# A change to a kernel

A Trainium2 kernel in Tile. Each change is traced through the code before it is run; then its result is given, and at the end why.

## The inputs

From the reference program:

~~~python
D_MODEL = 1024
BATCH = 1
SEQ = 512
DEPTH = 2
N_POOL_LAYERS = DEPTH // 2
N_ATTN_LAYERS = DEPTH - N_POOL_LAYERS
POOL_WINDOWS = (2, 4, 8, 16)
N_POOL_GROUPS = len(POOL_WINDOWS)
POOL_GROUP_DIM = D_MODEL // N_POOL_GROUPS
BRANCHES = ((128, 1), (512, 4), (2048, 16))
N_BRANCHES = len(BRANCHES)
HEAD_DIM = 64
N_HEADS = D_MODEL // HEAD_DIM
D_ATTN = N_HEADS * HEAD_DIM
ATTN_BLOCK = 128
D_FF = 2816
CONV_WIDTH = 3
EPS = 1e-6
ADA_SCALE = 0.5
GRID_W = 64
CTX_LEN = 256
N_HEADS_A = 4
DH_A = 64
DV_A = 2 * DH_A
WIDTH_A = N_HEADS_A * DV_A
N_HEADS_B = 4
DK_B = 64
DV_B = 64
WIDTH_BK = N_HEADS_B * DK_B
WIDTH_B = N_HEADS_B * DV_B
FN_GROUPS = 4
FN_GROUP_DIM = 64
WIDTH_C = FN_GROUPS * FN_GROUP_DIM
MIX_WIDTH = WIDTH_A + WIDTH_B + WIDTH_C
PROJ_SIZES = (WIDTH_A, WIDTH_A, WIDTH_A, WIDTH_BK, WIDTH_BK, WIDTH_BK, WIDTH_B, WIDTH_B, WIDTH_C)
PROJ_WIDTH = 3 * WIDTH_A + 3 * WIDTH_BK + 2 * WIDTH_B + WIDTH_C
CONV_W = 3
Q_BLOCK = 128
CHUNK = 64
ROPE_BASE = 10000.0
def setup_inputs(seed=0):
    out = dict(first_inputs(seed))
    for name, value in second_inputs(seed + 1).items():
        if name != "x":
            out[name + "_2"] = value
    return out
def setup_inputs(seed=0):
    import zlib
    import numpy as np
    out = dict(_drawn_inputs(seed))
    spreads = {}
    factors = {'norm1_g': 3.443,
     'kv_norm_g': 6.249,
     'kv_ada_b': 8.0,
     'ffn_conv_b': 8.0,
     'norm1_w_2': 2.738,
     'lam_qk_2': 3.605,
     'subln_w_2': 4.532,
     'hgrn_norm_w_2': 8.0,
     'conv_b_2': 6.706,
     'norm2_w_2': 4.69}
    for name, (base, spread) in spreads.items():
        noise = np.random.default_rng([zlib.crc32(name.encode()), seed]).standard_normal(out[name].shape)
        drawn = base * np.exp(spread * noise) if base else spread * noise
        out[name] = __import__('jax').numpy.asarray(drawn.astype(out[name].dtype))
    for name, factor in factors.items():
        out[name] = (out[name] * factor).astype(out[name].dtype)
    return out
~~~

## The kernel

This version passes the check below. Parts that the changes do not touch are left out, as marked.

~~~python
import math
from contextlib import ExitStack, nullcontext
from itertools import zip_longest
import numpy as np
import concourse.bass as bass
import concourse.tile as tile
from concourse import mybir
from concourse._compat import with_exitstack
F32 = mybir.dt.float32
F32R = mybir.dt.float32r
U8 = mybir.dt.uint8
AF = mybir.ActivationFunctionType
ALU = mybir.AluOpType
AX = mybir.AxisListType.X
PSUM = bass.MemoryType.PSUM
P = 128
D = 1024
DT = D // P
L = 512
LC = 256
FF = 2816
JT = FF // P
EPS = 1e-6
EXP_LN = "natural_log_exp_and_others"
NX = 2
LEVELS = (64, 32, 16, 8, 4, 2, 1)
def _cols(v):
    v = np.asarray(v)
    return v.reshape(-1, P).T
def _stationary(w):
    k, n = w.shape
    return np.ascontiguousarray(
        w.reshape(k // P, P, n // P, P).transpose(2, 1, 0, 3).reshape(n // P, P, k)
    )
def _moving(w, width):
    k, n = w.shape
    return np.ascontiguousarray(
        w.reshape(k // P, P, n // width, width).transpose(2, 1, 0, 3)
        .reshape(n // width, P, k // P * width)
    )
def _rows(w):
    return np.ascontiguousarray(w.T).reshape(-1, P, w.shape[0])
def _slopes(n):
    def pow2(m):
        start = 2.0 ** (-(2.0 ** -(math.log2(m) - 3)))
        return [start ** (i + 1) for i in range(m)]
    if math.log2(n).is_integer():
        s = pow2(n)
    else:
        c = 2 ** math.floor(math.log2(n))
        s = pow2(c) + pow2(2 * c)[0::2][: n - c]
    return -np.sort(-np.asarray(s, dtype=np.float32))
def _bias_tables():
    sl = _slopes(48).reshape(3, 16)
    neg = np.float32(-1e30)
    pos = np.arange(128)
    t_nat = 4 * (pos % 32) + pos // 32
    da = (t_nat[:, None] + 128) - np.arange(256)[None]
    j = np.arange(128)
    dj = j[:, None] - j[None]
    out = np.empty((16, 128, 2, 256), np.float32)
    for h in range(16):
        out[h, :, 0] = np.where((da >= 0) & (da <= 128), -sl[0, h] * da.astype(np.float32), neg)
        out[h, :, 1, :128] = np.where(dj >= 0, -sl[1, h] * (4 * dj).astype(np.float32), neg)
        ok = (dj >= 0) & (dj % 4 == 0)
        out[h, :, 1, 128:] = np.where(ok, -sl[2, h] * (4 * dj).astype(np.float32), neg)
    return out.reshape(16, 128, 512)
def _rope_tables():
    inv = np.float32(10000.0) ** (-np.arange(0, 32, 2, dtype=np.float32) / np.float32(32))
    t = np.arange(L)
    ar = (t // 64).astype(np.float32)[:, None] * inv
    ac = (t % 64).astype(np.float32)[:, None] * inv
    ang = np.concatenate([ar, ar, ac, ac], axis=-1).T
    ang = np.concatenate([ang, ang], axis=0)
    sign = np.where(np.arange(P) % 32 < 16, -1.0, 1.0).astype(np.float32)[:, None]
    return np.cos(ang).astype(np.float32), (np.sin(ang) * sign).astype(np.float32)
def _dft(n):
    i = np.arange(n)
    ang = 2.0 * np.pi * ((i[:, None] * i[None]) % n) / n
    return np.cos(ang), np.sin(ang)
def _dft_tables():
    cl, s_l = _dft(L)
    lat = np.concatenate([_moving(cl, L), _moving(s_l, L)], axis=0)
    cc, sc = _dft(LC)
    ctx = np.concatenate([_moving(cc, LC), _moving(sc, LC)], axis=2)
    c6, s6 = _dft(64)
    blk = np.zeros((P, 4, P))
    for s, n in ((0, L), (1, LC)):
        f = 1.0 / math.sqrt(n * 64)
        for b in (0, 64):
            blk[b:b + 64, 2 * s, b:b + 64] = c6 * f
            blk[b:b + 64, 2 * s + 1, b:b + 64] = -s6 * f
    return (lat.astype(np.float32), ctx[0].astype(np.float32),
            blk.reshape(P, 4 * P).astype(np.float32))
def _level_masks():
    i = np.arange(P)
    out = [np.eye(P)]
    for h in LEVELS[1:]:
        same = (i[:, None] // (2 * h)) == (i[None] // (2 * h))
        out.append(same & ((i[:, None] // h) != (i[None] // h)))
    return np.ascontiguousarray(np.stack(out, axis=1).astype(np.float32).reshape(P, 7 * P))
class Vecs:
    def __init__(self):
        self.at, self.parts, self.n = {}, [], 0
    def add(self, name, v):
        c = _cols(v)
        self.at[name] = (self.n, c.shape[1])
        self.parts.append(c)
        self.n += c.shape[1]
    def array(self):
        return np.ascontiguousarray(np.concatenate(self.parts, axis=1).astype(np.float32))
def _pack(i):
    i = {k: np.asarray(v) for k, v in i.items()}
    v = Vecs()
    v.add("eps", np.full(P, EPS, np.float32))
    v.add("one", np.ones(P, np.float32))
    v.add("ada_b", i["ada_b"])
    v.add("kv_ada_b", i["kv_ada_b"])
    v.add("b_ada_2", i["b_ada_2"])
    for n in ("norm1_g", "norm2_g", "kv_norm_g", "final_g", "norm1_w_2", "norm2_w_2", "final_norm_w_2",
              "pool_scale", "ffn_conv_w", "ffn_conv_b", "conv_w_2", "conv_b_2", "subln_w_2", "lb_param_2"):
        v.add(n, i[n])
    v.add("hgrn", np.concatenate([i["hgrn_norm_w_2"]] * 2, axis=1))
    a = {"vecs": v.array()}
    a["x"] = np.ascontiguousarray(i["x"][0].T.reshape(DT, P, L))
    a["ctx"] = np.ascontiguousarray(i["ctx_2"][0].T.reshape(DT, P, LC))
    a["c"] = np.ascontiguousarray(np.broadcast_to(i["c"].reshape(1, D), (P, D)))
    a["c2"] = np.stack([i["c_2"].reshape(D), i["c_ctx_2"].reshape(D)])
    a["lam"] = np.ascontiguousarray(np.broadcast_to(i["lam_qk_2"].reshape(1, -1), (P, 512)))
    a["ada0"] = _rows(i["ada_w"][0])
    a["ada1"] = _rows(i["ada_w"][1])
# ... lines 132 to 134 left out
    a["pin"] = _stationary(i["pool_w_in"][0])
    a["pgrp"] = np.concatenate([_stationary(i["pool_w_grp"][0][g]) for g in range(4)], axis=0)
    a["pout"] = _stationary(i["pool_w_out"][0])
    wkv = i["w_kv"].reshape(D, 2, 3, D)
    a["wk"] = _stationary(wkv[:, 0].reshape(D, 3 * D))
    a["wv"] = _stationary(wkv[:, 1].reshape(D, 3 * D))
    a["wq"] = _stationary(i["attn_w_q"][0])
    a["wo"] = _stationary(i["attn_w_o"][0])
    for l in range(2):
        a[f"up{l}"] = _stationary(i["ffn_w_up"][l])
        a[f"down{l}"] = _stationary(i["ffn_w_down"][l])
        w = i["w_in_2"][l]
        st = np.concatenate([w[:, 0:1024], w[:, 1536:2304], w[:, 2560:2816]], axis=1)
        a[f"in{l}"] = _stationary(st)
        a[f"inv{l}"] = _moving(np.concatenate([w[:, 2304:2560], w[:, 2816:3072], w[:, 1024:1536]], axis=1), 256)
        a[f"fnet{l}"] = _stationary(i["w_fnet_2"][l])
        a[f"out{l}"] = _stationary(i["w_out_2"][l])
# ... lines 152 to 155 left out
    a["dftl"], a["dftc"], a["dftb"] = _dft_tables()
    a["lmask"] = _level_masks()
    cnt = np.ones((4, 16), np.float32)
    for g, w in enumerate((2, 4, 8, 16)):
        cnt[g, :w] = np.float32(w) / np.arange(1, w + 1, dtype=np.float32)
    a["cnt"] = np.ascontiguousarray(np.broadcast_to(cnt.reshape(1, 64), (P, 64)))
    bd = np.kron(np.eye(2), np.ones((64, 64)))
# ... lines 163 to 165 left out
class Kern:
    def __init__(self, ctx, tc, aps, at, out):
        self.tc, self.nc, self.a, self.at, self.out = tc, tc.nc, aps, at, out
        nc = self.nc
        pool = lambda name, bufs, **k: ctx.enter_context(tc.tile_pool(name=name, bufs=bufs, reuse_waits="tile", **k))
        self.cst = pool("cst", 1)
        self.wp = pool("wp", 3)
        self.wk = pool("wk", 2)
        self.psum = None
        self.bg, self.bg_rate, self.bg_due = [], 0.0, 0.0
        self.last_silu = self.hold = None
        c = self.cst
        nv = aps["vecs"].shape[1]
        self.vecs = c.tile([P, nv], F32, name="vecs")
        nc.sync.dma_start(self.vecs, aps["vecs"])
        mats = c.tile([P, 2 * P], F32, name="mats")
        nc.sync.dma_start(mats, aps["mats"])
        self.ident = mats[:, 0:P]
        self.bdmask = mats[:, P:2 * P]
        self.ones, self.bones = (c.tile([P, P], F32R, name=n) for n in ("ones", "bones"))
        nc.vector.tensor_scalar(self.ones, self.ident, 0.0, 1.0, op0=ALU.mult, op1=ALU.add)
        nc.vector.tensor_copy(self.bones, self.bdmask)
    def v(self, name, j=None, n=1):
        o, m = self.at[name]
        if j is None:
            return self.vecs[:, o:o + m]
        return self.vecs[:, o + j:o + j + n]
    def behind(self):
        return nullcontext() if self.hold is None else self.tc.issue_after(self.hold.ins)
    def exp_tables(self):
        if self.last_silu is not None:
            with self.tc.issue_after(self.last_silu.ins):
                self.nc.scalar.preload_act_table_set(EXP_LN)
            self.last_silu = None
    def banks(self, **sizes):
        if self.psum:
            self.psum[0].__exit__(None, None, None)
        cm = self.tc.tile_pool(name="ps", bufs=1, reuse_waits="tile", space=PSUM)
        self.psum = cm, cm.__enter__(), sizes
    def bank(self, name="pa", tag="a"):
        _, pool, sizes = self.psum
        n, m = sizes[tag]
        return pool.tile([P, 512 * m], F32, tag=tag, name=name, bufs=n)
    def wprep(self, src, pool=None, eng=None, bufs=2):
        nc = self.nc
        self.run_bg()
        r = self.wp.tile([P, 1024], F32, tag="wr", name="wr", bufs=2)
# ... lines 213 to 217 left out
        if pool is None:
            hi = self.wp.tile([P, 1024], F32R, tag="wh", name="wh")
            lo = self.wp.tile([P, 1024], F32R, tag="wl", name="wl")
        else:
            hi, lo = (pool.tile([P, 1024], F32R, tag=t, name=t, bufs=bufs) for t in ("wxh", "wxl"))
# ... lines 223 to 225 left out
    def mm3(self, ps, whi, wlo, hhi, hlo, first, last):
        mm = self.nc.tensor.matmul
        mm(ps, whi, hhi, start=first, stop=False)
        mm(ps, whi, hlo, start=False, stop=False)
        mm(ps, wlo, hhi, start=False, stop=last)
    def acc(self, ps, W, H, cols, ks=None):
        n = len(H)
        for k in range(n) if ks is None else ks:
            self.mm3(ps, *stationary(W, k), H[k][0][:, cols], H[k][1][:, cols], k == 0, k == n - 1)
    def split(self, src, hi, lo):
        self.nc.scalar.activation(hi, src, AF.Copy)
        self.nc.vector.tensor_tensor(lo, src, hi, op=ALU.subtract)
    def gemv_chunk(self, w, chunk, jobs):
        nc = self.nc
        for t in range(4 * chunk, 4 * chunk + 4):
            r = self.gp.tile([P, D], F32, tag="ada", name="ada", bufs=3)
            nc.sync.dma_start(r, w[t])
            for q, (cond, _, mod) in enumerate(jobs):
                o = r if q == len(jobs) - 1 else self.gp.tile([P, D], F32, tag="adao", name="adao", bufs=1)
# ... lines 245 to 251 left out
    def pace(self, jobs, calls, start=0):
        self.bg = jobs
        self.bg_rate = 4.0 * len(jobs) / calls
        self.bg_due = -start * self.bg_rate
    def run_bg(self, all=False):
        self.bg_due += self.bg_rate
        while self.bg and (all or self.bg_due >= 1.0):
            self.bg_due -= 1.0
            with self.tc.high_priority(-100):
                done = next(self.bg[0], self) is self
            if done:
                self.bg.pop(0)
    def gain(self, name, g, sc):
        t = self.cst.tile([P, sc.shape[-1]], F32, name=name)
        self.nc.vector.scalar_tensor_tensor(t, sc, 1.0, g, op0=ALU.add, op1=ALU.mult)
        return t
    def stat_new(self, n):
        return self.wk.tile([P, 256], F32, tag=f"st{n}", name=f"st{n}", bufs=1)
    def stat_add(self, a, src, first, eng=None, scale=1.0):
        nc = self.nc
        if first:
            nc.scalar.activation(a, src, AF.Square, scale=scale)
        else:
            t = self.wk.tile([P, 256], F32, tag="sq", name="sq")
            nc.scalar.activation(t, src, AF.Square, scale=scale)
            (eng or nc.vector).tensor_tensor(a, a, t, op=ALU.add)
    def sums(self, a, ones, n, ps=None):
        nc = self.nc
        hi = self.wk.tile([P, n], F32R, tag=f"rhi{n}", name="rhi", bufs=1)
        lo = self.wk.tile([P, n], F32R, tag=f"rlo{n}", name="rlo", bufs=1)
        self.split(a, hi, lo)
        if ps is None:
            ps = self.bank("prs", "s")[:, :n]
        nc.tensor.matmul(ps, ones, hi, start=True, stop=False)
        self.last_sum = nc.tensor.matmul(ps, ones, lo, start=False, stop=True)
        return ps
    def rstd(self, a, ones, dim, n, out=None, plus=None, ps=None):
# ... lines 289 to 291 left out
        v = self.wk.tile([P, n], F32, tag=f"rv{n}", name="rv", bufs=1)
        y = self.wk.tile([P, n], F32, tag=f"ry{n}", name="ry", bufs=1)
        r = self.wk.tile([P, n], F32, tag="rstd", name="rstd") if out is None else out
# ... lines 295 to 305 left out
    def modulate(self, src, A, B, rstd, hi, lo):
        nc = self.nc
        n = src.shape[-1]
        t = self.wk.tile([P, 256], F32, tag="mt", name="mt", bufs=3)[:, :n]
        nc.vector.scalar_tensor_tensor(t, src, A, rstd, op0=ALU.mult, op1=ALU.mult)
        nc.scalar.activation(hi, t, AF.Identity, bias=B)
        self.last_lo = nc.vector.scalar_tensor_tensor(lo, t, B, hi, op0=ALU.add, op1=ALU.subtract)
    def resid(self, x, ps, gate):
        self.nc.vector.scalar_tensor_tensor(x, ps, gate, x, op0=ALU.mult, op1=ALU.add)
def hl(pool, name, n, tag=None, bufs=1):
    if not isinstance(tag, tuple):
        tag = ((tag or name) + "h", (tag or name) + "l")
    return tuple(pool.tile([P, n], F32R, tag=t, name=f"{name}{q}", bufs=bufs) for t, q in zip(tag, "hl"))
def both(pool, name, n, tag=None, skip=48):
    t = pool.tile([P, 2 * n + (64 if skip else 0)], F32R, tag=tag or name, name=name, bufs=1)
    return t[:, skip:skip + n], t[:, skip + n:skip + 2 * n]
class Seg:
    def __init__(self, n):
        self.n = n
        self.groups = [(s, 256) for s in range(0, n, 256)]
        self.x = self.H = None
    def new_h(self, pool):
        if self.n == 256:
            pool.tile([P, 48], F32, tag="hpad", name="hpad")
        self.H = [hl(pool, f"h{k}_{self.n}", self.n) for k in range(DT)]
        if self.n == 256:
            pool.tile([P, 16], F32, tag="hpad2", name="hpad2")
def stationary(w, k):
    return w[0][:, k * P:(k + 1) * P], w[1][:, k * P:(k + 1) * P]
def final_part(K, segs, tail, wsrc, Hs, gates, done, more=None):
    stats, sums, started = {}, {}, set()
    early = getattr(done, "sums", None)
    due = min(10, tail * len(Hs[0]) - 1)
    def add(seg, s, m, n):
        xs = seg.x[n][:, s:s + m]
        K.stat_add(stats[seg, s][0], xs, n == 0)
        if more:
            K.stat_add(stats[seg, s][1], xs, n == 0, None, more[1](n))
    for seg in segs:
        for s, m in seg.groups:
            if done:
                stats[seg, s] = [K.stat_new(f"{seg.n}_{s}")]
                if more:
                    stats[seg, s].append(more[0].tile([P, 256], F32, name=f"more{s}"))
# ... lines 350 to 358 left out
    if tail:
        nk = len(Hs[0])
        each = max(8 // nk, 1)
        W = {}
# ... lines 363 to 381 left out
def lead_in(K, segs, outs, wsrcs, Hs, shared=False):
    W = [s if isinstance(s, tuple) else K.wprep(s) for s in wsrcs]
    for si, (seg, H) in enumerate(zip(segs, Hs)):
        for s, m in seg.groups:
            cs = slice(s, s + m)
            jobs = [(k, w, o) for k in range(DT) for w, o in zip(W, outs)]
            if shared and seg.n == 256:
                jobs = [(k, w, o) for w, o in zip(W, outs) for k in range(DT)]
            for k, w, o in jobs:
                K.mm3(o[si][:, cs], *stationary(w, k), H[k][0][:, cs], H[k][1][:, cs], k == 0, k == DT - 1)
def ffn(K, pool, segs, up, down, taps, conv, gates, stages, ring, tail, done, more=None):
    nc = K.nc
    G = {}
    Hs = [seg.H for seg in segs]
    def evac(j, outs):
        G[j] = [hl(pool, f"g{j % ring}_{seg.n}", seg.n) if seg.n == L else both(pool, f"g{j % ring}_{seg.n}", seg.n)
                for seg in segs]
        for seg, (pa, pv), (hi, lo) in zip(segs, outs, G[j]):
            n = seg.n
            ca = pool.tile([P, n], F32, tag=f"ca{n}", name="ca", bufs=2)
# ... lines 402 to 408 left out
            else:
                other = cv = pool.tile([P, n], F32, tag=f"cv{n}", name="cv", bufs=2)
# ... lines 411 to 448 left out
def pool_mixer(K, pool, seg, lead, gates, done):
    nc = K.nc
    a = K.a
    cnt = pool.tile([P, 64], F32, name="cnt", bufs=1)
    nc.sync.dma_start(cnt, a["cnt"])
    H = seg.H
# ... lines 455 to 463 left out
    def project(g):
        ps = K.bank("pi", "b")
        for t in range(2):
            W = K.wprep(a["pin"][2 * g + t])
            K.acc(ps[:, 512 * t:512 * t + 512], W, H, slice(0, L))
        return [ps[:, 512 * t:512 * t + 512] for t in range(2)]
    def pooling(g, pss):
        w = (2, 4, 8, 16)[g]
        pooled = []
        for t in range(2):
            bufs = []
            for q in range(3):
                u = pool.tile([P, 16 + L], F32, tag=f"u{q}", name=f"u{q}", bufs=2)
# ... lines 477 to 493 left out
    def mix(g, pooled):
        for t in range(2):
            n = 2 * g + t
            W = K.wprep(a["pgrp"][n])
            ps = K.bank("pg")
            K.acc(ps, W, pooled, slice(0, L))
            hi, lo = hl(pool, f"mx{n}", L)
            sc = K.v("pool_scale", n)
            nc.scalar.activation(hi, ps, AF.Copy, scale=sc)
            nc.vector.scalar_tensor_tensor(lo, ps, sc, hi, op0=ALU.mult, op1=ALU.subtract)
            mixed[n] = (hi, lo)
# ... lines 505 to 516 left out
def dilated_attention(K, pool, HK, seg, gates, done):
    nc = K.nc
    a = K.a
    H = seg.H
    def by_residue(t):
        return t.rearrange("p (j r) -> p r j", r=4)
    def halves(t):
        return t.rearrange("p (i r j) -> p i r j", i=4, r=4)
    def project(p):
# ... lines 526 to 533 left out
        def to_tokens(b):
            pt = K.bank("pv").rearrange("p (u n) -> p u n", u=4)
            for u in range(4):
                nc.tensor.transpose(pt[:, u], v[b][:, u], K.ident)
            nc.scalar.activation(v[b], pt, AF.Copy)
        for kind, b in jobs:
            if (kind, b) in pre:
                ps = pre[(kind, b)]
            else:
                W = K.wprep(a["w" + kind][b * 8 + p])
# ... lines 544 to 549 left out
            t = pool.tile([P, L], F32, tag=f"{kind}{b}", name=f"{kind}{b}", bufs=2)
# ... lines 551 to 563 left out
    def attend(p, q, k, v):
        nm = pool.tile([P, 2, 2, 4], F32, tag="nm", name="nm", bufs=2)
        den = pool.tile([P, 2, 2, 4], F32, tag="den", name="den", bufs=2)
        biases, probs = [], []
        for hh in range(2):
            biases.append(pool.tile([P, 2, 256], F32, tag="bias", name="bias", bufs=2))
            nc.sync.dma_start(biases[hh].rearrange("p a b -> p (a b)"), a["bias"][2 * p + hh])
            probs.append(pool.tile([P, 8, 256], F32, tag="pr", name="pr", bufs=2))
        for kind in range(2):
            S = [K.bank("ps", "b").rearrange("p (u c) -> p u c", u=4) for _ in range(2)]
# ... lines 574 to 590 left out
        other = pool.tile([P, 2, 2, 4], F32, tag="other", name="other", bufs=2)
# ... lines 592 to 595 left out
        m = pool.tile([P, 2, 4], F32, tag="mj", name="mj", bufs=2)
        e = pool.tile([P, 2, 2, 4], F32, tag="ej", name="ej", bufs=2)
        tot = pool.tile([P, 2, 2, 4], F32, tag="tot", name="tot", bufs=2)
# ... lines 599 to 608 left out
        cb = pool.tile([P, 2, 4], F32, tag="cb", name="cb", bufs=2)
# ... lines 610 to 612 left out
        O = K.bank("po", "s")
        started = [False, False]
        for kind in range(2):
            for u0 in (0, 2):
                ps = K.bank("pt", "b").rearrange("p (u c h n) -> p u c h n", u=2, c=2, h=2)
                pt = pool.tile([P, 2, 2, 2, P], F32, tag="pt", name="pt", bufs=2)
# ... lines 619 to 632 left out
                for u in (u0, u0 + 1):
                    for c in range(int(kind == 0 and u == 0), 2):
                        for hh in range(2):
                            rows = slice(64 * hh, 64 * hh + 64)
                            if kind == 0:
                                vv = v[0][:, u - 1 + c, rows]
                                o = O[rows].rearrange("p (r j) -> p r j", r=4)[:, :, 32 * u:32 * u + 32]
                            else:
                                vv = v[1 + c][:, u, rows]
                                o = O[rows, 128 * u:128 * u + 128]
                            nc.tensor.matmul(o, vv, pt[:, u - u0, c, hh], start=not started[hh],
                                             stop=(kind == 1 and u == 3 and c == 1))
                            started[hh] = True
        if p < 6:
            hi, lo = hl(pool, f"o{p % 2}", L)
# ... lines 648 to 651 left out
    def out_part(first, n, outs, done):
        final_part(K, [seg], 8 if done else 0, lambda t: a["wo"][t][:, first * P:(first + n) * P], [outs], gates, done)
    cur = project(0)
    outs = []
# ... lines 656 to 664 left out
class Mixer:
    def __init__(self, K, seg, li, is_ctx, pool, keep):
        self.K, self.nc, self.seg, self.n, self.li = K, K.nc, seg, seg.n, li
        self.is_ctx, self.pool, self.qpool, self.keep = is_ctx, pool, pool, keep
        self.nb = seg.n // P
        self.only_state = is_ctx and li == 1
        self.q, self.k, self.hg = {}, {}, {}
        nc = K.nc
        self.va = self.cos = None
    def values_pool(self, pool):
        self.kvpool = pool
        if not self.is_ctx:
            nc = self.nc
            self.cos = pool.tile([P, L], F32, name="cos")
            self.sin = pool.tile([P, L], F32, name="sin")
            nc.sync.dma_start(self.cos, self.K.a["cos"])
            nc.sync.dma_start(self.sin, self.K.a["sin"])
        self.va = pool.tile([P, self.nb, 512], F32, name=f"va{self.n}")
        if self.is_ctx:
            self.keep["va"] = self.va
    def out(self, name, pool=None):
        return (pool or self.pool).tile([P, self.n], F32, tag=name, name=name, bufs=1)
    def begin(self, tmp, other=None):
        K, li, nc, seg = self.K, self.li, self.nc, self.seg
        a = K.a
        self.tmp = tmp
        self.cat = {}
        if other:
            self.lmask = other.lmask
            if li == 1:
                self.ln0, self.lb = other.ln0, other.lb
        else:
            self.lmask = self.pool.tile([P, 7, P], U8, name="lmask")
            flat = self.lmask.rearrange("p a b -> p (a b)")
            for c in (slice(0, 448), slice(448, 896)):
                raw = tmp.tile([P, L], F32, tag="gu", name="lmraw", bufs=2)
                nc.sync.dma_start(raw[:, :448], a["lmask"][:, c])
                nc.gpsimd.tensor_copy(flat[:, c], raw[:, :448])
            if li == 1:
                self.bound_logs()
        self.ih = self.pool.tile([P, self.nb, 256], F32, tag="ih", name="ih", bufs=1)
    @staticmethod
    def lead(mixers, order, pool, own):
        K, li = mixers[0].K, mixers[0].li
        ws = [K.wprep(K.a[f"in{li}"][n], *((pool, None, own) if i < own else ())) for i, n in enumerate(order)]
        for m in mixers:
# ... lines 711 to 713 left out
            else:
                outs = [[K.bank("pj")] for _ in range(2)]
                if len(ws) > 2:
                    b = K.bank("pj", "b")
                    outs += [[b[:, 512 * i:512 * i + 512]] for i in range(len(ws) - 2)]
            lead_in(K, [m.seg], outs, ws, [m.seg.H], shared=True)
            for n, o in zip(order, outs):
                m.evac(n, o[0])
    @staticmethod
    def project_all(mixers, order):
        K, li = mixers[0].K, mixers[0].li
        a = K.a
        for n in order:
            if isinstance(n, int):
                W = K.wprep(a[f"in{li}"][n])
# ... lines 729 to 734 left out
            W = [K.wprep(src[:, h * 1024:(h + 1) * 1024]) for h in range(2)]
            for m in mixers:
                m.moving(n, W)
    def project(self, order):
        Mixer.project_all([self], order)
    def moving(self, n, W):
        K, nc, seg = self.K, self.nc, self.seg
        if n == "uf":
            self.uf = [both(self.pool, f"uf{t}", self.n, f"zz{t}", 0) for t in range(2)]
        for blk in range(self.nb):
            s = slice(128 * blk, 128 * blk + 128)
            ps = K.bank("pv")[:, :256]
            for kt in range(DT):
                hh, lo = seg.H[kt]
                w = W[kt // 4]
                ws = slice((kt % 4) * 256, (kt % 4) * 256 + 256)
                nc.tensor.matmul(ps, hh[:, s], w[0][:, ws], start=kt == 0, stop=False)
                nc.tensor.matmul(ps, hh[:, s], w[1][:, ws], start=False, stop=False)
                nc.tensor.matmul(ps, lo[:, s], w[0][:, ws], start=False, stop=kt == DT - 1)
            if n == "uf":
                for t in range(2):
                    K.split(ps[:, 128 * t:128 * t + 128], self.uf[t][0][:, s], self.uf[t][1][:, s])
            elif n == "ih":
                nc.scalar.activation(self.ih[:, blk], ps, AF.Copy)
            else:
                h = int(n[2])
                nc.scalar.activation(self.va[:, blk, 256 * h:256 * h + 256], ps, AF.Copy)
    def evac(self, n, ps):
        K, nc = self.K, self.nc
        if n < 8:
# ... lines 765 to 768 left out
            elif self.is_ctx:
                t = self.k[h] = self.keep["k", h] = self.kvpool.tile([P, self.n], F32, name=f"kc{h}")
# ... lines 771 to 775 left out
            raw = self.tmp.tile([P, L], F32, tag="gu", name="rraw", bufs=2)
            rot = self.tmp.tile([P, L], F32, tag="gs", name="rrot", bufs=2)
# ... lines 778 to 789 left out
        if name == "og":
            u = self.tmp.tile([P, self.n], F32, tag="gu", name="gu", bufs=2)
# ... lines 792 to 797 left out
    def bound_logs(self):
        K, nc = self.K, self.nc
        l0, l1 = K.v("lb_param_2", 0, 4), K.v("lb_param_2", 4, 4)
        m, e0, e1, self.ln0, self.lb = (self.pool.tile([P, 4], F32, name=f"lb{q}") for q in range(5))
        nc.vector.tensor_tensor(m, l0, l1, op=ALU.max)
        nc.vector.tensor_tensor(e0, l0, m, op=ALU.subtract)
        nc.vector.tensor_tensor(e1, l1, m, op=ALU.subtract)
        nc.scalar.activation(e0, e0, AF.Exp)
        nc.scalar.activation(e1, e1, AF.Exp)
        nc.vector.tensor_tensor(e0, e0, e1, op=ALU.add)
        nc.scalar.activation(e0, e0, AF.Ln)
        nc.vector.tensor_tensor(m, m, e0, op=ALU.add)
        nc.vector.tensor_tensor(self.ln0, l0, m, op=ALU.subtract)
        nc.vector.tensor_tensor(self.lb, l1, m, op=ALU.subtract)
        nc.scalar.activation(self.lb, self.lb, AF.Exp)
    def gates_of(self, name, pr, ps):
        K, nc, n = self.K, self.nc, self.n
        z = self.tmp.tile([P, n], F32, tag="gs", name="gz", bufs=2)
        u, a = (self.tmp.tile([P, n], F32, tag="gu", name="gu", bufs=2) for _ in range(2))
        nc.scalar.activation(z, ps, AF.Copy)
        nc.scalar.activation(u, z, AF.Abs)
        nc.scalar.activation(u, u, AF.Exp, scale=-1.0)
# ... lines 820 to 822 left out
        if ("kz", pr) not in self.hg:
            for q in ("kz", "zz"):
                self.hg[q, pr] = self.pool.tile([P, 2 * n], F32, tag=f"{q}{pr}", name=f"{q}{pr}", bufs=1)
        back = name == "zb"
        D, C, X, Y = (self.hg[q, pr][:, o:o + n] for q in ("kz", "zz") for o in (0, n))
        half = lambda t, odd: t.rearrange("p (g two) -> p g two", two=2)[:, :, odd]
        if self.li == 0:
            for odd in range(2):
# ... lines 831 to 840 left out
    def scores(self, pr, pool):
        K, nc, nb, n = self.K, self.nc, self.nb, self.n
        kz, XY = self.hg["kz", pr], self.hg["zz", pr]
        lo, up = slice(0, n), slice(n, 2 * n)
        queries = not self.only_state
        w = 2 * n if queries else n
        own = "c" if self.is_ctx else ""
        out = None
        def products(kt, qt, h):
            S = K.bank("ph", "b").rearrange("p (h u c) -> p h u c", h=2, u=4)[:, :, :nb]
            for c in range(nb):
                cs = slice(c * P, c * P + P)
                for hh in range(2):
                    rows = slice(64 * hh, 64 * hh + 64)
                    nc.tensor.matmul(S[:, hh, c], kt[rows, cs], qt[rows, cs], start=True, stop=True)
            if h == 0:
                nc.scalar.activation(out, S, AF.Copy)
            elif h >= 32:
                for b in range(128 // h):
                    r, c = slice(h * b, h * b + h), slice(h * (b ^ 1), h * (b ^ 1) + h)
                    nc.scalar.activation(out[r, :, :, c], S[r, :, :, c], AF.Copy)
            else:
                mk = self.lmask[:, LEVELS.index(h), None, :].to_broadcast([P, nb, P])
                for hh in range(2):
                    nc.vector.copy_predicated(out[:, hh], mk, S[:, hh])
        def view(t, part, h):
            m = 4 if h < 64 else 2
            part = {4: (slice(0, 4, 3), slice(1, 3)), 2: (slice(0, 1), slice(1, 2))}[m][part]
            return t.rearrange("p (g m h) -> p g m h", m=m, h=h)[:, :, part]
        def each(t, part, h):
            r = view(t, part, 1) if h < 64 else t.rearrange("p (g m h) -> p g m h", m=2, h=1)[:, :, slice(part, part + 1)]
            return r.to_broadcast(list(r.shape[:3]) + [h])
        def decays(XY, h):
            m = 4 if h < 64 else 2
            n1 = n // h
            r = pool.tile([P, n1], F32, tag=f"{own}xy{h}", name="xy", bufs=1 if h < 64 else 2)
            pairs = r.rearrange("p (q g m) -> p q g m", q=2, m=m // 2)
            X, Y = XY[:, 0:n1], XY[:, n1:2 * n1]
            for q, (x, y) in enumerate(((X, Y), (Y, X))):
                nc.vector.tensor_tensor(pairs[:, q], each(x, 0, h)[:, :, :, 0], each(y, 1, h)[:, :, :, 0], op=ALU.mult)
            return r
        new = lambda: pool.tile([P, w], F32, tag=f"{own}cq", name="cq", bufs=2)
        mult = lambda o, x, y: nc.vector.tensor_tensor(o, x, y, op=ALU.mult)
        D, C, X, Y = kz[:, lo], kz[:, up], XY[:, lo], XY[:, up]
        if queries:
            qh = self.hg["qh", pr]
            out = pool.tile([P, 2, nb, P], F32, tag=f"{own}at", name="at", bufs=1)
            t = new()
            ks, Cq = t[:, lo], t[:, up]
            nc.vector.tensor_tensor(ks, C, D, op=ALU.add)
            products(ks, qh, 0)
            mult(Cq, qh, X)
            products(C, Cq, 1)
        r = new()
        mult(view(r[:, lo], 0, 1), view(C, 0, 1), each(X, 1, 1))
        nc.scalar.activation(view(r[:, lo], 1, 1), view(D, 1, 1), AF.Copy)
        mult(view(D, 1, 1), view(C, 1, 1), each(X, 0, 1))
        if queries:
# ... lines 899 to 902 left out
        XY = decays(XY, 1)
        D = kz[:, 0:w]
        for h in LEVELS[-2::-1]:
            C = r
# ... lines 907 to 909 left out
            mult(view(r, 0, h), view(C, 0, h), each(XY[:, :w // h], 1, h))
            nc.scalar.activation(view(r, 1, h), view(D, 1, h), AF.Copy)
            mult(view(D, 1, h), view(C, 1, h), each(XY[:, :w // h], 0, h))
            XY = decays(XY, h)
        m = n // P
        return out, (r[:, lo], D[:, lo]), (D[:, up], r[:, up]) if queries else None, (XY[:, m:2 * m], XY[:, 0:m])
    def recur(self, pr, pool, kd, etot):
        K, nc, nb = self.K, self.nc, self.nb
        states = {}
        for d, order in enumerate((range(nb), range(nb - 1, -1, -1))):
            prev = None if self.is_ctx else self.keep["S", pr, d]
            order = list(order)
            if not self.is_ctx:
                states[d, order[0]] = prev
                order.pop()
            m = len(order)
            pt = K.bank("pt", "s")[:, :m * P]
            for i, c in enumerate(order):
                nc.tensor.transpose(pt[:, i * P:i * P + P], kd[d][:, c * P:c * P + P], K.ident)
            kT = pool.tile([P, 3 * P], F32, tag="kT", name="kT", bufs=1)[:, :m * P]
            nc.scalar.activation(kT, pt, AF.Copy)
            pd = K.bank("pds", "s")[:, :m * P].rearrange("p (c t) -> p c t", t=P)
            for i, c in enumerate(order):
                nc.tensor.matmul(pd[:, i], kT[:, i * P:i * P + P], self.ih[:, c, 128 * pr:128 * pr + 128], start=True, stop=True)
            dS = pool.tile([P, 3, P], F32, tag="dS", name="dS", bufs=1)[:, :m]
            nc.vector.tensor_tensor(dS, pd, K.bdmask[:, None, :].to_broadcast([P, m, P]), op=ALU.mult)
            for i, c in enumerate(order):
                if i + 1 == m and self.is_ctx:
                    S = self.keep["S", pr, d] = self.keep["pool"].tile([P, P], F32, name=f"S{pr}{d}")
                else:
                    S = pool.tile([P, P], F32, tag=f"S{d}{c}{self.n}", name=f"S{d}{c}")
# ... lines 941 to 947 left out
    def hgrn_pair(self, pr, pool):
        K, nc, li, n, nb = self.K, self.nc, self.li, self.n, self.nb
# ... lines 950 to 953 left out
        O = K.bank("ph", "s")[:, :n]
        for hh in range(2):
# ... lines 956 to 963 left out
        osb = pool.tile([P, L], F32, tag="osb", name="osb", bufs=1)[:, :n]
# ... lines 965 to 967 left out
        for s in range(0, n, 256):
            cs = slice(s, s + 256)
            sq = K.wk.tile([P, 256], F32, tag="sq", name="osq")
# ... lines 971 to 975 left out
    def fourier(self, pool):
        K, nc, li, n = self.K, self.nc, self.li, self.n
# ... lines 978 to 980 left out
        two = lambda name, m, i: hl(pool, name, m, tag=(tags[i], tags[i + 1]))
        dr = pool.tile([P, 2 * P], F32, tag=tags[0], name="dftr", bufs=1)
# ... lines 983 to 986 left out
        if self.is_ctx:
            Wc = K.wprep(a["dftc"])
            F = lambda f, kt: tuple(w[:, f * 512 + kt * 256:f * 512 + kt * 256 + 256] for w in Wc)
        y = {}
        for f in range(2):
            ps = [K.bank("pf")[:, :n] for _ in range(2)]
            for kt in range(self.nb):
                if self.is_ctx:
                    W = F(f, kt)
                else:
                    if kt % 2 == 0:
                        Wl = K.wprep(a["dftl"][f][:, kt * 512:kt * 512 + 1024])
                    W = tuple(w[:, (kt % 2) * 512:(kt % 2) * 512 + 512] for w in Wl)
# ... lines 1000 to 1011 left out
        for t in range(2):
            W = K.wprep(a[f"fnet{li}"][t])
# ... lines 1014 to 1017 left out
    def lam(self, pool):
        K, nc, li = self.K, self.nc, self.li
        t = self.tmp.tile([P, L], F32, tag="gu", name="lam", bufs=2)
        nc.sync.dma_start(t, K.a["lam"])
        v = t.rearrange("p (l a b d) -> p l a b d", l=2, a=2, b=2)
        pr = pool.tile([P, 2, 64], F32, name="lampr")
        s = pool.tile([P, 2], F32, name="lams")
        self.neg_lam = pool.tile([P, 1], F32, name="neglam")
        nc.vector.tensor_tensor(pr, v[:, li, :, 0], v[:, li, :, 1], op=ALU.mult)
        nc.vector.tensor_reduce(s, pr, axis=AX, op=ALU.add)
# ... lines 1028 to 1031 left out
        self.subln = pool.tile([P, 1], F32, name="subln")
        nc.vector.tensor_scalar(self.subln, K.v("subln_w_2", li), 1.0 - lam_init, None, op0=ALU.mult)
    def attend(self, h, pool):
        K, nc, n, nb = self.K, self.nc, self.n, self.nb
# ... lines 1036 to 1041 left out
        for qb in range(nb):
            qs = slice(qb * P, qb * P + P)
            den = pool.tile([P, 2], F32, tag="aden", name="aden", bufs=4)
            p0, p1 = pr = [pool.tile([P, nk], F32, tag=f"p{c}", name=f"p{c}", bufs=2) for c in range(2)]
            for c in range(2):
                rows = slice(64 * c, 64 * c + 64)
                S = K.bank("pS", "b")
# ... lines 1049 to 1052 left out
                m = pool.tile([P, 1], F32, tag="am", name="am", bufs=4)
# ... lines 1054 to 1059 left out
            at = pool.tile([P, nk], F32, tag="aT", name="aT", bufs=2)
            if qb % 2 == 0:
                O = K.bank("pO", "s")[:, :256]
# ... lines 1063 to 1073 left out
            ob = pool.tile([P, 256], F32, tag="aob", name="aob", bufs=2)
            nc.scalar.activation(ob, O, AF.Copy)
            sq = pool.tile([P, 256], F32, tag="asq", name="asq", bufs=1)
# ... lines 1077 to 1082 left out
        else:
            hi = self.pool.tile([P, n], F32R, tag=("qh0", "qh1", "og0", "og1")[h], name=f"att{h}h", bufs=1)
            if h == 0:
                self.att_lo = self.pool.tile([P, 2 * n], F32R, tag="ih", name="att01l", bufs=1)
            lo = self.att_lo[:, h * n:h * n + n] if h < 2 else self.tmp.tile([P, n], F32R, tag="gu", name=f"att{h}l", bufs=2)
# ... lines 1088 to 1090 left out
    def finish(self, gates, done):
        K, w = self.K, self.K.a[f"out{self.li}"]
        seg = self.seg
        late = 4
        first = [k for k in range(8) if not 4 - late <= k < 4]
        final_part(K, [seg], 0, lambda n: [w[n][:, 0:(4 - late) * P], w[n][:, 4 * P:8 * P]] if late < 4 else w[n][:, 4 * P:8 * P],
                   [[self.cat[k] for k in first]], gates, None)
        final_part(K, [seg], 2, lambda n: w[n][:, (4 - late) * P:4 * P],
                   [[self.cat[k] for k in range(4 - late, 4)]], gates, done)
@with_exitstack
def fused_blocks(ctx, tc, aps, at, out):
    K = Kern(ctx, tc, aps, at, out)
    K.banks(a=(2, 1), s=(2, 1), b=(2, 2))
    nc = K.nc
    cst = K.cst
    class Stack:
        def __init__(self, side):
            self.side, self.open_ = side, []
        def push(self, name):
            cm = tc.tile_pool(name=name, bufs=1, reuse_waits="tile", side=self.side)
            p = cm.__enter__()
            self.open_.append(cm)
            return p
        def pop(self, n=1):
            for _ in range(n):
                self.open_.pop().__exit__(None, None, None)
    left, right = Stack("left"), Stack("right")
    mods = [cst.tile([P, 48], F32, name=f"mod{l}") for l in range(2)]
    kvmod = cst.tile([P, 16], F32, name="kvmod")
    mods2 = [cst.tile([P, 48], F32, name=f"mod2{l}") for l in range(2)]
    cmods2 = [cst.tile([P, 48], F32, name=f"cmod2{l}") for l in range(2)]
    dram = ctx.enter_context(tc.tile_pool(name="dram", bufs=1, space=bass.MemoryType.DRAM))
    def job(key, chunk, jobs):
        return K.gemv_chunk(aps[key], chunk, jobs)
    def jobs1(l):
        return [(rows["c"], K.v("ada_b", 48 * l, 48), mods[l])]
    def jobs2(l, chunk):
        r = [(rows["c2"], K.v("b_ada_2", 48 * l, 48), mods2[l])]
        if l == 0 or chunk < 4:
            r.append((rows["cc2"], K.v("b_ada_2", 48 * l, 48), cmods2[l]))
        return r
    gains = {}
    def gain(name, g, sc):
        def f():
            if name not in gains:
                gains[name] = K.gain(name, g, sc)
            return gains[name]
        return f
    lat, con = Seg(L), Seg(LC)
    def new_x(pool, seg):
        seg.x = [pool.tile([P, seg.n], F32, name=f"x{i}_{seg.n}") for i in range(DT)]
    def norm(seg, s, r, targets):
        for H, A, B in targets:
            for k in range(DT):
                K.modulate(seg.x[k][:, s:s + 256], A[:, k:k + 1], B[:, k:k + 1], r,
                           H[k][0][:, s:s + 256], H[k][1][:, s:s + 256])
    def plain_norm(seg, targets):
        for s, m in seg.groups:
            st = K.stat_new(f"{seg.n}_{s}")
            for i in range(DT):
                K.stat_add(st, seg.x[i][:, s:s + m], i == 0)
            norm(seg, s, K.rstd(st, K.ones, D, 256), targets)
    def grouped(f):
        def done(seg, sums):
            rs = [K.rstd(None, K.ones, D, 256, ps=ps) for ps in sums]
            for (s, m), r in zip(seg.groups, rs):
                f(seg, s, r)
            K.hold = K.last_lo
        done.sums = lambda st: K.sums(st[0], K.ones, 256)
        return done
    right.push("pad").tile([P, 48], F32, name="pad")
    hlp = right.push("hl")
    new_x(right.push("x"), lat)
    K.gp = left.push("gp0")
    pm = left.push("pm")
    def together(*jobs):
        for _ in zip_longest(*jobs):
            pass
    def load_x(i):
        nc.sync.dma_start(lat.x[i], aps["x"][i])
    rows = {"c": K.gp.tile([P, D], F32, name="row_c")}
# ... lines 1172 to 1176 left out
    c2 = K.gp.tile([2, D], F32, name="c2")
    nc.sync.dma_start(c2, aps["c2"])
    K.last_silu = nc.scalar.activation(c2, c2, AF.Silu)
    rows2 = dram.tile([2, D], F32, name="rows2")
    K.exp_tables()
    def load_rows():
        for q, n in enumerate(("c2", "cc2")):
            rows[n] = K.gp.tile([P, D], F32, name=f"row_{n}")
            nc.sync.dma_start(rows[n], rows2[q:q + 1, :].to_broadcast([P, D]))
# ... lines 1186 to 1189 left out
    ones = pm.tile([P, P], F32, name="ones32")
    nc.gpsimd.memset(ones, 1.0)
    ps = K.bank("prs", "s")
    for i in range(DT):
        sq = pm.tile([P, 16 + L], F32, tag="u0", name="sq0", bufs=2)[:, :L]
# ... lines 1195 to 1197 left out
    def first_half(h):
        A = K.gain(f"A10{h}", K.v("norm1_g", 4 * h, 4), mods[0][:, 8 + 4 * h:12 + 4 * h])
        for (s, m), r in zip(lat.groups, stats):
            for k in range(4 * h, 4 * h + 4):
                K.modulate(lat.x[k][:, s:s + m], A[:, k - 4 * h:k - 4 * h + 1], mods[0][:, k:k + 1], r,
                           lat.H[k][0][:, s:s + m], lat.H[k][1][:, s:s + m])
# ... lines 1204 to 1210 left out
    def to_ffn(A, B):
        def done(seg, s, r):
            if s == 0:
                seg.new_h(hlp)
            norm(seg, s, r, [(seg.H, A(), B)])
        return grouped(done)
# ... lines 1217 to 1219 left out
    K.run_bg(all=True)
# ... lines 1221 to 1223 left out
    HK = []
    rs = {}
    def to_attention(seg, s, r):
        if s == 0:
            seg.new_h(hlp)
            HK.extend(hl(hkp, f"hk{k}", L) for k in range(DT))
        rs[s] = r
        norm(seg, s, r, [(HK, gain("Akv", K.v("kv_norm_g"), kvmod[:, 8:16])(), kvmod)])
        if s:
            for q in (0, s):
                norm(seg, q, rs[q], [(seg.H, gain("A11", K.v("norm1_g", 8, DT), mods[1][:, 8:16])(), mods[1])])
# ... lines 1235 to 1237 left out
    K.run_bg(all=True)
# ... lines 1239 to 1246 left out
    K.gp = left.push("gp1")
# ... lines 1248 to 1250 left out
    def first_context():
        con.new_h(hcp)
        plain_norm(con, [(con.H, gain("C10", K.v("norm1_w_2", 0, DT), cmods2[0][:, 8:16])(), cmods2[0])])
        yield
    K.pace([job("ada20", c, jobs2(0, c)) for c in range(4)] + [first_context()] +
           [job("ada20", c, jobs2(0, c)) for c in range(4, 12)], 70, 0)
    xcd = [dram.tile([P, LC], F32, name=f"xcd{i}") for i in range(DT)]
    xd = [dram.tile([P, L], F32, name=f"xd{i}") for i in range(DT)]
    final_r = {}
    def to_second(seg, sums):
        seg.new_h(hlp)
        A = K.cst.tile([P, DT], F32, name="B10")
# ... lines 1263 to 1265 left out
        for (s, m), (ps, pm) in zip(seg.groups, sums):
            e = fp.tile([P, 256], F32, name=f"eps{s}")
# ... lines 1268 to 1271 left out
        for (s, m), (ps, _) in zip(seg.groups, sums):
            final_r[s] = K.rstd(None, K.ones, D, 256, out=hcp.tile([P, 256], F32, name=f"final{s}"), ps=ps)
    def both_sums(st):
        ps = K.bank("prs", "s")
        return [K.sums(t, K.ones, 256, ps[:, 256 * i:256 * i + 256]) for i, t in enumerate(st)]
    to_second.sums = both_sums
# ... lines 1278 to 1280 left out
    K.run_bg(all=True)
    left.pop(2)
    for li in range(2):
# ... lines 1284 to 1288 left out
        def load_x(pool, tiles):
            for i in tiles:
                lat.x[i] = pool.tile([P, L], F32, name=f"x{i}_{L}")
                nc.sync.dma_start(lat.x[i], xd[i])
                if not last:
                    for s, m in lat.groups:
                        xs = lat.x[i][:, s:s + m]
                        nc.vector.scalar_tensor_tensor(xs, xs, K.v("final_g", i), final_r[s], op0=ALU.mult, op1=ALU.mult)
        def first_x():
            lat.x = [None] * DT
            load_x(right.push(f"xa{li}"), range(NX))
        M = Mixer(K, lat, li, False, left.push(f"mo{li}"), keep)
        tmp = left.push(f"mt{li}")
# ... lines 1302 to 1304 left out
        C = Mixer(K, con, li, True, left.push(f"co{li}"), keep)
# ... lines 1306 to 1309 left out
        both = [C, M]
# ... lines 1311 to 1319 left out
        else:
# ... lines 1321 to 1343 left out
            for i in range(0, DT, 2):
                t = tmp.tile([P, L], F32, tag=("gu", "gs")[i // 4], name=f"xc{i}", bufs=2)
# ... lines 1346 to 1387 left out
        def to_last(seg, s, r, li=li):
            if s == 0:
                seg.new_h(hlp)
            norm(seg, s, r, [(seg.H, gain(f"B2{li}", K.v("norm2_w_2", 8 * li, DT), mods2[li][:, 32:40])(),
                               mods2[li][:, 24:32])])
        M.finish(lambda g, n: mods2[li][:, 16 + n:17 + n], grouped(to_last))
        left.pop(4)
        K.gp = left.push(f"gp2{li}")
# ... lines 1396 to 1398 left out
            def to_next(seg, s, r):
                if s == 0:
                    seg.new_h(hlp if seg is lat else hcp)
                m = mods2[1] if seg is lat else cmods2[1]
                with tc.high_priority(-200 if seg is lat else 0):
                  norm(seg, s, r, [(seg.H, gain(f"B11{seg.n}", K.v("norm1_w_2", 8, DT), m[:, 8:16])(), m)])
        else:
            op = left.push("out")
            def to_next(seg, s, r):
                for k in range(DT):
                    o = op.tile([P, 256], F32, tag="o", name="o", bufs=4)
                    nc.vector.scalar_tensor_tensor(o, seg.x[k][:, s:s + 256], K.v("final_norm_w_2", k), r,
                                                   op0=ALU.mult, op1=ALU.mult)
                    nc.sync.dma_start(out[k][:, s:s + 256], o)
# ... lines 1413 to 1415 left out
        K.run_bg(all=True)
# ... lines 1417 to 1420 left out
def kernel(**inputs):
    import concourse.bacc as _bacc
    from concourse.bass_utils import run_bass_kernel_spmd as _run
    arrays, at = _pack(inputs)
    nc = _bacc.Bacc("TRN2", target_bir_lowering=False, num_devices=1)
    feed, aps = {}, {}
    for name, v in arrays.items():
        feed[f"in_{name}"] = v
        aps[name] = nc.dram_tensor(f"in_{name}", v.shape, mybir.dt.from_np(v.dtype), kind="ExternalInput").ap()
    out = nc.dram_tensor("out_0", (DT, P, L), F32, kind="ExternalOutput").ap()
# ... lines 1431 to 1435 left out
~~~

## The check

Each version is built for the chip and then run in the instruction-level simulator with its race detector on. The run must end, and the outputs must be finite and agree with the reference within bounds. A version can fail by a data race, a semaphore race, a deadlock, NaN or inf, wrong values, a read of memory that it has not written, or a refusal by the build. The simulator fills memory that was never written with NaN and refuses most reads of bytes that still belong to an earlier tile. Tile gives a tile its slot at its first write; tiles of one tag take their slots in the order in which the code first writes them, while other ready work may be reordered; a deadlock over slots is found when the kernel is built.

## Change 1, to the kernel above

~~~diff
--- before.py
+++ after.py
@@ -98,7 +98,9 @@
     for h in LEVELS[1:]:
         same = (i[:, None] // (2 * h)) == (i[None] // (2 * h))
         out.append(same & ((i[:, None] // h) != (i[None] // h)))
-    return np.ascontiguousarray(np.stack(out, axis=1).astype(np.float32).reshape(P, 7 * P))
+    m = np.stack(out, axis=1)
+    m = np.concatenate([m[b:b + 64, :, b:b + 64] for b in (0, 64)], axis=0)
+    return np.ascontiguousarray(m.astype(np.float32).reshape(P, 7 * 64))
 class Vecs:
     def __init__(self):
         self.at, self.parts, self.n = {}, [], 0
@@ -694,12 +696,10 @@
             if li == 1:
                 self.ln0, self.lb = other.ln0, other.lb
         else:
-            self.lmask = self.pool.tile([P, 7, P], U8, name="lmask")
-            flat = self.lmask.rearrange("p a b -> p (a b)")
-            for c in (slice(0, 448), slice(448, 896)):
-                raw = tmp.tile([P, L], F32, tag="gu", name="lmraw", bufs=2)
-                nc.sync.dma_start(raw[:, :448], a["lmask"][:, c])
-                nc.gpsimd.tensor_copy(flat[:, c], raw[:, :448])
+            self.lmask = self.pool.tile([P, 7, 64], U8, name="lmask")
+            raw = tmp.tile([P, L], F32, tag="gu", name="lmraw", bufs=2)
+            nc.sync.dma_start(raw[:, :448], a["lmask"])
+            nc.gpsimd.tensor_copy(self.lmask.rearrange("p a b -> p (a b)"), raw[:, :448])
             if li == 1:
                 self.bound_logs()
         self.ih = self.pool.tile([P, self.nb, 256], F32, tag="ih", name="ih", bufs=1)
@@ -847,22 +847,28 @@
         own = "c" if self.is_ctx else ""
         out = None
         def products(kt, qt, h):
-            S = K.bank("ph", "b").rearrange("p (h u c) -> p h u c", h=2, u=4)[:, :, :nb]
+            S = K.bank("ph", "b")[:, :2 * nb * 64].rearrange("p (h u c) -> p h u c", h=2, u=nb)
             for c in range(nb):
-                cs = slice(c * P, c * P + P)
-                for hh in range(2):
-                    rows = slice(64 * hh, 64 * hh + 64)
-                    nc.tensor.matmul(S[:, hh, c], kt[rows, cs], qt[rows, cs], start=True, stop=True)
+                for b in (0, 64):
+                    ks = slice(c * P + b, c * P + b + 64)
+                    qs = ks if h < 64 else slice(c * P + 64 - b, c * P + 128 - b)
+                    for hh in range(2):
+                        rows = slice(64 * hh, 64 * hh + 64)
+                        nc.tensor.matmul(S[b:b + 64, hh, c], kt[rows, ks], qt[rows, qs], start=True, stop=True)
             if h == 0:
-                nc.scalar.activation(out, S, AF.Copy)
-            elif h >= 32:
-                for b in range(128 // h):
-                    r, c = slice(h * b, h * b + h), slice(h * (b ^ 1), h * (b ^ 1) + h)
-                    nc.scalar.activation(out[r, :, :, c], S[r, :, :, c], AF.Copy)
+                nc.scalar.activation(near, S, AF.Copy)
+            elif h == 32:
+                for b in range(4):
+                    r, c = slice(32 * b, 32 * b + 32), slice(32 * (b & 1 ^ 1), 32 * (b & 1 ^ 1) + 32)
+                    nc.scalar.activation(near[r, :, :, c], S[r, :, :, c], AF.Copy)
+            elif h == 64:
+                for b in (0, 64):
+                    nc.scalar.activation(out[b:b + 64, :, :, 64 - b:128 - b], S[b:b + 64], AF.Copy)
+                    nc.scalar.activation(out[b:b + 64, :, :, b:b + 64], near[b:b + 64], AF.Copy)
             else:
-                mk = self.lmask[:, LEVELS.index(h), None, :].to_broadcast([P, nb, P])
-                for hh in range(2):
-                    nc.vector.copy_predicated(out[:, hh], mk, S[:, hh])
+                mk = self.lmask[:, LEVELS.index(h), None, :].to_broadcast([P, 2 * nb, 64])
+                flat = lambda t: t.rearrange("p h u c -> p (h u) c")
+                nc.vector.copy_predicated(flat(near), mk, flat(S))
         def view(t, part, h):
             m = 4 if h < 64 else 2
             part = {4: (slice(0, 4, 3), slice(1, 3)), 2: (slice(0, 1), slice(1, 2))}[m][part]
@@ -885,6 +891,7 @@
         if queries:
             qh = self.hg["qh", pr]
             out = pool.tile([P, 2, nb, P], F32, tag=f"{own}at", name="at", bufs=1)
+            near = pool.tile([P, 2, nb, 64], F32, tag="cnear" if self.is_ctx else "osb", name="near", bufs=1)
             t = new()
             ks, Cq = t[:, lo], t[:, up]
             nc.vector.tensor_tensor(ks, C, D, op=ALU.add)
~~~

### Trace

1. The hunks in order.
- `_level_masks`: keeps the two diagonal 64×64 blocks per level; the `lmask` input goes from [128, 896] to [128, 448].
- `begin`: the U8 `lmask` tile becomes [P, 7, 64]; one DMA into `raw[:, :448]` (tag `gu`), one GpSimd copy.
- `products`: `S` becomes a contiguous view of the first `2*nb*64` columns of a tag-`b` PSUM tile; matmuls are 64×64×64, four per chunk; levels below 64 go to `near`; level 64 fills `out`; one `copy_predicated` replaces two.
- `scores`: new SBUF tile `near` [P, 2, nb, 64], tag `cnear` (context) or `osb` (latent), `bufs=1`.

2. Mask. `m` has shape [128, 7, 128]. `m[0:64, :, 0:64]` and `m[64:128, :, 64:128]` are joined on axis 0 to [128, 7, 64], reshaped to 448 columns. For h ≤ 32 `same` holds only inside blocks of 2h ≤ 64, so nothing masked-in lies off the diagonal blocks. Index `LEVELS.index(h)`: h=16 gives 2, h=1 gives 6; the list is eye, 32, 16, 8, 4, 2, 1, so entry 2 is 16 and entry 6 is 1. The DMA writes `raw[:, :448]` and the copy reads exactly these columns. The removed loop takes with it one DMA, one copy and one `gu` allocation, and no later reader needs them.

3. Values of the score blocks. For h < 64, `qs = ks`: partitions b..b+63 hold keys c·128+b.., columns hold queries of the same half. That is the old diagonal block. For h=64, b=0: keys 0..63, `qs` = c·128+64..c·128+127; b=64: keys 64..127, `qs` = c·128+0..c·128+63. The copy sends `S[0:64]` to `out[0:64, :, :, 64:128]` and `S[64:128]` to `out[64:128, :, :, 0:64]`, as the old `b ^ 1` copy did.

4. Level 32. `b & 1 ^ 1` parses as `(b & 1) ^ 1`. b=0: rows 0..31, columns 32..63. b=1: rows 32..63, columns 0..31. b=2: rows 64..95, columns 32..63 (old absolute 96..127). b=3: rows 96..127, columns 0..31 (old 64..95). All four agree with the old mapping.

5. Is everything written before it is read? `products(ks, qh, 0)` copies all of `S` into `near`; the loops write both partition halves, both `hh`, every c, so all of `S` is written. `LEVELS[-2::-1]` runs 2, 4, 8, 16, 32, 64, so 64 comes last and `near` is complete when copied. The four copies at level 64 cover all of `out`. The call of `products` inside this loop is in the left-out lines 907 to 909.

6. The tag `osb`. `near` for the latent mixer is 2·4·64 = 512 fp32, the size of `osb` [P, L]. With one slot, `near` is released after the level-64 copies. The `osb` tile of `hgrn_pair` is allocated after `O` is accumulated, and the lines that link the two (950 to 967) are left out. The printed lines show no cycle, and whether both use one pool is not shown either.

7. PSUM banks before the change. Tag `b` is `(2, 2)`: tiles of 1024 fp32, two banks. The old view `h=2, u=4`, c=128 puts `hh=0` at columns 0..511 (first bank) and `hh=1` at 512..1023 (second bank). The `[:, :, :nb]` slice kept this stride for nb=2 too. So each row tile had a bank of its own.

8. PSUM banks after the change. Latent, nb=4: `[:, :512]`, `hh=0` at columns 0..255, `hh=1` at 256..511, bytes 0..2047 of the partition: one bank. Context, nb=2: `[:, :256]`, `hh=0` at 0..127, `hh=1` at 128..255: the same bank again.

9. The matmul order by hand, nb=4.
- c=0, b=0, hh=0: operands on partitions 0..63, output partitions 0..63, columns 0..63.
- c=0, b=0, hh=1: operands on partitions 64..127, output partitions 0..63, columns 256..319.
- c=0, b=64, hh=0 then hh=1: output partitions 64..127, columns 0..63 then 256..319.
- c=2, b=0: columns 128..191 then 384..447.
- c=3, b=64, last: columns 192..255 then 448..511.
`for hh in range(2)` is innermost, so each neighbouring pair differs in row tile (0 against 64) and writes the same bank and the same two quadrants.

10. Can two such writes be in flight together? The Trainium skill, "TensorE: Matmul & The Clock Gate", states that the row tile follows the operands' start partition and that matmuls on distinct row groups run concurrently, starting a few nanoseconds apart; they start and end in program order, but overlap. The Trainium skill, "PSUM — Partial Sum Buffer", states that different row tiles must not access one bank at the same time, that software has to synchronise them, and that two such writes into one bank and quadrant raised the collision error at four or more fp32 columns. Here each matmul writes 64 columns. Column tiles b=0 and b=64 may share a bank; the `hh` pair may not.

11. Does any line order the pair? Both read `kt` and `qt`, already waited for by the first; their output columns are disjoint, so no data dependency joins them. Tile gives two TensorE instructions queue order only, which does not cover different row tiles in one bank. No `issue_after`, barrier or other instruction stands between them in `products`. The bank conflict is therefore present from the first call, `products(ks, qh, 0)`, in every `scores` with `queries` true.

12. Written-bits. Every matmul has `start=True, stop=True`. A later start clears bits in the bank but not data, and nothing accumulates, so finished blocks keep their values.

13. Readers and operands. ScalarE and VectorE accesses to `S` are serialised against TensorE per bank by Tile. `copy_predicated` has one PSUM input; `mk` and `flat(near)` start at partition 0; the view `(h u)` merges because `S` is now contiguous (stride nb·64 for h). Each `activation` has input and output on the same partitions, with starts 0, 32, 64 or 96. Each matmul output is 64 columns, inside one bank, starting at partition 0 or 64.

14. Space. `lmask` shrinks by 448 bytes per partition; `cnear` adds 1024; latent `near` adds nothing if the pool is shared. The total cannot be formed from the printed lines, so a refusal for space is possible but not shown.

15. Weighing. Indices, masks and coverage agree with the old code. The fault that follows from printed lines is step 11: unordered writes from row tiles 0 and 64 into one PSUM bank and quadrant, present on every schedule. A refusal for space or a slot deadlock on `osb` would come earlier, at build, but neither is shown. The forecast is a PSUM bank conflict reported as a data race.

Verdict before the run: it fails with a data race (chance of passing: 17 in 100).

### Result

The version failed with a data race.

~~~text
PsumBankConflict: PSUM bank conflict (core 0): PE WRITE(ph_13010) and the earlier PE WRITE(ph_13010) both use PSUM bank 2, partitions 0-31, and nothing orders them: the earlier instruction is PE instruction #6991 and engine PE is only synchronized with PE instructions through #6963. PSUM collision: two Tensor Engine matmuls from different row tiles (stationary operands at SBUF partitions 0 and 64, tiling mode 64x64) write the same PSUM bank quadrant (partitions 0-63 and 0-63) without ordering. The PE array runs different row tiles of one tiling mode concurrently; on trn2 this is NRT error 1004 (PSUM_COLLISION) at 4 or more fp32 columns per matmul and silently wrong sums at 1-2 columns.
Prior Instruction I-13011 :  PE Matmult wait:S[DVE_49]>=1573 out=[dt.float32@ph_13010_set:[[1024, 64], [1, 64]]] in=[dt.float32@qh0_12581_set:[[256, 64], [1, 64]], dt.float32@cq_13008_set:[[512, 64], [1, 64]]] start_tensor_calc=True stop_tensor_calc=True tile_size=(64, 64) tile_position=(0, 0) 
Current Instruction I-13012 :  PE Matmult out=[dt.float32@ph_13010_set+128:[[1024, 64], [1, 64]]] in=[dt.float32@qh0_12581_set+16384:[[256, 64], [1, 64]], dt.float32@cq_13008_set+32768:[[512, 64], [1, 64]]] start_tensor_calc=True stop_tensor_calc=True tile_size=(64, 64) tile_position=(64, 0) 
~~~

## Trying a fix

Steps 8 to 11 found this fault. I-13011 and I-13012 are the context pair at c=0, b=0 of `products(ks, qh, 0)`; offset +128 is `hh=1` at nb=2. The repair tried here gives each `hh` its own bank, so `copy_predicated` needs one call per `hh`.

~~~diff
--- before.py
+++ after.py
@@ -848,5 +848,5 @@
         out = None
         def products(kt, qt, h):
-            S = K.bank("ph", "b")[:, :2 * nb * 64].rearrange("p (h u c) -> p h u c", h=2, u=nb)
+            S = K.bank("ph", "b").rearrange("p (h u c) -> p h u c", h=2, u=8)[:, :, :nb]
             for c in range(nb):
                 for b in (0, 64):
@@ -867,7 +867,7 @@
                     nc.scalar.activation(out[b:b + 64, :, :, b:b + 64], near[b:b + 64], AF.Copy)
             else:
-                mk = self.lmask[:, LEVELS.index(h), None, :].to_broadcast([P, 2 * nb, 64])
-                flat = lambda t: t.rearrange("p h u c -> p (h u) c")
-                nc.vector.copy_predicated(flat(near), mk, flat(S))
+                mk = self.lmask[:, LEVELS.index(h), None, :].to_broadcast([P, nb, 64])
+                for hh in range(2):
+                    nc.vector.copy_predicated(near[:, hh], mk, S[:, hh])
         def view(t, part, h):
             m = 4 if h < 64 else 2
~~~

With `u=8` and c=64, `hh=0` starts at column 0 and `hh=1` at column 512, for both values of nb. Each bank then receives writes from one row tile only, with column tiles 0 and 64 on disjoint partitions. No tile grows, and the failing version already passed the build with the same tags. Hidden risks are wrong values in a later level or a race behind the first one; the traced indices and coverage make both unlikely. Chance of passing: 88 in 100.

The patched version passed the check.

The pass confirms that the bank split ends the reported conflict and that the simulated values hold; no run was made on a chip. The patch cures the fault without added waits. It gives up the single `copy_predicated` of the change. "needs one call per `hh`" is too strong: the stride of 512 columns rules out only the merge `(h u)`, so a call over unmerged dimensions is not excluded. The printed lines show no second place to mend.

## Why change 1 failed

The rule that decides the case stands in the message and in the Trainium skill, "PSUM — Partial Sum Buffer": different row tiles of one tiling mode must not write one bank and quadrant at once, and software has to keep them apart. The same innermost `for hh` loop stood in the passing kernel, protected by the view `h=2, u=4`, whose `hh` stride of 4·128 = 512 columns gave each row tile its own bank. A chip would be harmed: these matmuls write 64 columns, and the page reports error 1004 from 4 columns up.

The trace in hindsight. Step 11 decided it, on the bank arithmetic of steps 7 and 8, which holds. Step 9 is false where it says that each neighbouring pair writes the same two quadrants: this holds for the two `hh` matmuls of one `b`, while neighbours across a change of `b` write different quadrants.

The doubts of steps 6 and 14 are settled: the version built and ran, so there was no slot deadlock on `osb` and no refusal for space, and the patched version keeps the `near` line unchanged. Step 5 rested on left-out lines for the loop's call of `products`, step 6 on the left-out link in `hgrn_pair`. The index and mask checks of steps 2 to 4 are borne out in the simulator by the patched version, which keeps the mask layout, the matmul slices and the level-32 and level-64 copies.

To carry over. When a change repacks the view of a PSUM tile written by matmuls whose operands start in different row tiles (0 and 64 here), recompute each output's column offset against the bank of 512 fp32 columns: writes from different row tiles of one tiling mode to the same partition quadrant that nothing else orders need different banks, or a wait or an explicit drain between them.
